# Hybrid encoder layer: two attention groups, output mixing, gated FFN

A Trainium2 kernel in raw Bass, and a series of changes to it. Each change is traced through the code, then its result is given.

Five engine streams run in one block through setup, normalisation, projection, attention, mixing and FFN; `phase_end` drains an engine and waits for `phase_done` at `5 * k`. Each fp32 operand of `product` is split into a float32r high part, copied by ACT, and a low part, subtracted by Pool or DVE, and `product` issues three matmuls on the parts into one PSUM bank. A projection works through nine pairs of column blocks with products in `bank[slot]` and head means in `bank[4 + slot]`; attention pipelines its query tiles with lags of one to four steps; the FFN adds its down products into `y` through four alternating banks. Between engines only semaphores give order: most counters rise once per finished item and are awaited at that item's running number.

## The inputs

The reference program's inputs, by name, type and shape:

~~~text
x_prompt: float32 [1, 1024, 1024]
x_sample: float32 [1, 512, 1024]
meta_tokens: float32 [16, 1024]
t5_table: float32 [32, 8]
norm1_g: float32 [1, 1024]
w_in: float32 [1, 1024, 2304]
qn_a_g: float32 [1, 64]
kn_a_g: float32 [1, 64]
rpb_a: float32 [1, 8, 15, 31]
qn_b_g: float32 [1, 64]
kn_b_g: float32 [1, 64]
sink_b: float32 [1, 8]
outn_a_g: float32 [1, 512]
outn_b_g: float32 [1, 512]
w_out: float32 [1, 1024, 1024]
norm2_g: float32 [1, 1024]
w_gate: float32 [1, 1024, 2816]
w_up: float32 [1, 1024, 2816]
w_down: float32 [1, 2816, 1024]
~~~

## The kernel

This version passes the check below. Parts that the changes do not touch are left out, as marked.

~~~python
from contextlib import ExitStack
import numpy as np
import concourse.bass as bass
from concourse import mybir
F32 = mybir.dt.float32
F32R = mybir.dt.float32r
ALU = mybir.AluOpType
ACT = mybir.ActivationFunctionType
P = 128
D = 1024
KT = D // P
SEG = 512
NSEG = 3
NA = 8
HD = 64
META = 16
FF = 2816
NF = FF // P
GRID = 64
SCALE = HD ** -0.5
EPS = 1e-6
WIN = 384
MK = META + 2
KEYS = MK + WIN
SLOTS = NA + 4
SEG_TILES = SEG // P
GEO = {"prompt": (16, 8), "sample": (8, 16)}
NT = {"prompt": 8, "sample": 4}
SEGS = {"prompt": (0, 1), "sample": (2,)}
PAD_A = 32
LEN_A = 800
LEN_BM = 144
LEN_B = 656
REL_M = 271
REL_B = 767
LEN_T5 = REL_M + REL_B
MASKED = -1e30
STEP = {"prompt": 3, "sample": 4}
PT_SET = {"prompt": 0, "sample": 12}
PT_CHUNKS = 29
PHASES = [("prompt", "A"), ("prompt", "B"), ("sample", "A"), ("sample", "B")]
def kind_of_tile(t, nt):
    return 0 if t == 0 else 2 if t == nt - 1 else 1
def base_of_tile(t, nt):
    return min(max(t - 1, 0), nt - 3)
def hybrid_encoder_layer(nc, x_prompt, x_sample, meta_tokens, t5_table, norm1_g, w_in, qn_a_g, kn_a_g,
# ... lines 47 to 51 left out
    BASE, END = 16512, 229344
# ... lines 53 to 59 left out
        def __init__(self, offset):
            self.offset = offset
# ... lines 62 to 154 left out
    line_a_dram = nc.dram_tensor("line_a_dram", [6, NA, LEN_A], F32, kind="Internal").ap()
    line_b_dram = nc.dram_tensor("line_b_dram", [3, NA, LEN_B], F32, kind="Internal").ap()
    table_a = nc.dram_tensor("table_a", [2, 3, NA, P, WIN], F32, kind="Internal").ap()
    table_b = nc.dram_tensor("table_b", [3, NA, P, KEYS], F32, kind="Internal").ap()
    with ExitStack() as ctx:
        bank = [ctx.enter_context(nc.psum_tensor(f"bank{i}", [P, 512], F32)) for i in range(8)]
        def sem(name):
            return ctx.enter_context(nc.semaphore(name))
# ... lines 163 to 263 left out
        stored = sem("stored")
        def wait(eng, s, v):
            if not isinstance(v, int) or v > 0:
                eng.wait_ge(s, v)
        def waits_apart(eng, *waits):
            for s, v in waits:
                wait(eng, s, v)
            eng.sem_inc(passed[eng.engine], 1)
        def phase_end(eng, k):
            eng.drain().then_inc(phase_done, 1)
            eng.wait_ge(phase_done, 5 * k)
        def product(pe, out, lhs, rhs, start, stop):
            pe.matmul(out, lhs[0], rhs[0], start=start, stop=False, skip_group_check=True)
            pe.matmul(out, lhs[0], rhs[1], start=False, stop=False, skip_group_check=True)
            return pe.matmul(out, lhs[1], rhs[0], start=False, stop=stop, skip_group_check=True)
        def f32(ap):
            return ap.bitcast(F32)
        END_OF = {}
# ... lines 282 to 285 left out
        def norm_tiles(g):
            first = 0 if g == 0 else 5 + 4 * (g - 1)
            src = x_of["sample"] if g == 2 else x_of["prompt"]
            t0 = 0 if g == 2 else g * SEG
            tiles = [(first + i, P, i * P, src[t0 + i * P:t0 + (i + 1) * P, :]) for i in range(4)]
            if g == 0:
                tiles.append((first + 4, META, SEG, meta_tokens[:, :]))
            return tiles
        def pairs(eng, body):
            with eng.Fori(0, 4) as i:
                body(i, "q", i)
            with eng.Fori(0, 4) as i:
                body(i + 4, "kv", i)
            body(8, "kvb", 0)
        def columns(kind, slot, i):
            if kind == "q":
                return i * P + (0 if slot == 0 else 1536)
            if kind == "kv":
                return i * P + (512 if slot == 0 else 1024)
            return 2048 if slot == 0 else 2176
        def normed_number(g, kind, slot, i):
            return 13 * g + (2 * i + slot if kind == "q" else i + 8 if kind == "kv" else 12)
        def v_number(g, kind, i):
            return 5 * g + (i if kind == "kv" else 4)
        def units(g, kind, slot):
            u = [(0, SEG, bank[slot], bank[4 + slot])]
            if g == 0 and kind != "q":
                u.append((SEG, META, bank[2 + slot], bank[5]))
            return u
        def v_turns(g, kind):
            v = raw[1]
            if kind == "kvb" or g == 2:
                return [(v[:, t * P:(t + 1) * P], P, bank[6], t * P) for t in range(4)]
            return [(v[:, t * 64:(t + 1) * 64], 64, bank[6 + t // 4], (t % 4) * P) for t in range(8)]
# ... lines 320 to 352 left out
        class Att:
            def __init__(self, a):
# ... lines 355 to 360 left out
                self.qs = qs[self.seq]
            def tile(self, p, hh, t):
                return TILE0[self.a] + (2 * p + hh) * self.nt + t
            def head(self, p, hh):
                return 8 * self.a + 2 * p + hh
            def staged(self, p, hh):
                return 10 * self.a + 2 * p + hh
# ... lines 368 to 393 left out
            def pt_out(self, hh, t):
                first = PT_SET[self.seq] * hh + t + STEP[self.seq] * base_of_tile(t, self.nt)
                step = STEP[self.seq]
                return [x[:, first:first + 2 * step + 1:step, :] for x in (pth, ptl)]
            def tiles_of_block(self, b):
                return [t for t in range(self.nt) if base_of_tile(t, self.nt) <= b < base_of_tile(t, self.nt) + 3]
# ... lines 400 to 424 left out
            def v_of(self, p, hh):
                col = (p * 2 + hh) * HD if self.group == "A" else (p // 2) * HD + 512
                return [v[:, 0:self.nt, bass.ds(col, HD)] for v in (vh, vl)]
            def v_stage(self, hh):
                first = 4 * hh if self.seq == "sample" else 0
                return [v[:, first:first + self.nt, :] for v in (vsh, vsl)]
# ... lines 431 to 436 left out
        def bias_count(a, p, hh):
            return 16 * ((5 if hh == 0 else 4) * a + p + 1)
        def steps(eng, at_, step):
            def body(p, before):
                for hh in range(2):
                    for t in range(at_.nt):
                        step(p, hh, t, True, hh == 1 or before)
# ... lines 444 to 448 left out
        def back(at_, p, hh, t, lag, now, before):
            if t >= lag:
                return (p, hh, t - lag) if now else None
            if not before:
                return None
            return (p, 0, t - lag + at_.nt) if hh == 1 else (p - 1, 1, t - lag + at_.nt)
        def head_before(p, hh):
            return (p, 0) if hh == 1 else (p - 1, 1)
        def mix_tile(i, slot):
            flat = qm[:, :, :, :].rearrange("p g k c -> p g (k c)")
            seg = flat[:, bass.ds(i // 2, 1), :].rearrange("p o (k c) -> p (o k) c", k=KT)
            return seg[:, :, bass.ds((i % 2) * 2 * P + slot * P, P)]
        def wrapped(p):
            return p % 4
        UP_BANKS = [bank[5], bank[3], bank[4]]
        def down_bank(t, half):
            return [bank[3], bank[4], bank[6], bank[7]][2 * (t % 2) + half]
        blk = ctx.enter_context(nc.Block())
        @blk.sync
        def _(sp):
            with nc.allow_non_contiguous_dma("bias rows of 31 and per-head gains"):
# ... lines 470 to 485 left out
                for q, seq in enumerate(("prompt", "sample")):
                    R, W = GEO[seq]
# ... lines 488 to 517 left out
            def lay_out_a(q):
                R, W = GEO["prompt" if q == 0 else "sample"]
# ... lines 520 to 545 left out
            def attention_loads(a):
                A = Att(a)
# ... lines 548 to 550 left out
                def load(p, hh):
                    dst, src = A.bias_load(p, hh)
                    sp.dma_start(dst, src).then_inc(bias_in[hh], 16)
                def room(p, hh):
                    if A.group == "A":
                        sp.wait_ge(bias_ready, 9 * (a // 2) + 2 * p + hh + 2)
                    else:
                        sp.wait_ge(maxed, A.tile(p, hh, A.nt - 1) + 1)
# ... lines 559 to 612 left out
        def _(pool):
            pool.memset(line_a[:, :], 0.0).then_inc(line_zero, 1)
            phase_end(pool, END_OF["setup"])
            def project(g):
                def weight_lo(it):
                    for slot in range(2):
                        pool.wait_ge(w_hi, 18 * g + it * 2 + slot + 1)
                        pool.tensor_tensor(wl[slot][:, :, :], wraw[slot][:, :, :], f32(wh[slot][:, :, :]),
                                           ALU.subtract).then_inc(w_lo, 1)
                def body(it, kind, i):
                    if kind != "kvb":
                        weight_lo(it + 1)
                weight_lo(0)
                pairs(pool, body)
                phase_end(pool, END_OF[f"proj{g}"])
            def attention(a):
                A = Att(a)
# ... lines 630 to 632 left out
                def stage(p, hh):
                    waits_apart(pool, (q_hi, A.staged(p, hh) + 1))
                    for src, hi, lo in A.q_parts(wrapped(p), hh):
                        op = pool.tensor_tensor(lo, src, f32(hi), ALU.subtract)
                    op.then_inc(q_lo, 1)
                    pool.wait_ge(q_lo, A.staged(p, hh) + 1)
# ... lines 639 to 653 left out
                def step(p, hh, t, now, before):
                    b = back(A, p, hh, t, 1, now, before)
                    if b:
                        m = A.tile(*b)
                        if b[2] == 0:
                            waits_apart(pool, (inv_done, m + 1), (m_turned, A.head(b[0], b[1]) - 1))
                        else:
                            waits_apart(pool, (inv_done, m + 1))
                        pool.tensor_scalar(pmeta[:, b[1], b[2] * META:(b[2] + 1) * META],
                                           logit[:, b[2] % 4, 0:META], rinv[:, b[1], b[2]:b[2] + 1], None,
                                           ALU.mult).then_inc(meta_kept, 1)
                    if now and t == 2 and hh == 1:
                        pool.wait_ge(meta_kept, m + 1)
                        stage(p + 1, 0)
                    if now and t == nt - 2:
# ... lines 669 to 672 left out
                    if now and t == nt - 1:
                        h = A.head(p, hh)
                        waits_apart(pool, (o_done, h))
                        col = (p * 2 + hh) * HD if A.group == "A" else (p // 2) * HD + 512
                        for src, dst in ((vmh, bdh), (vml, bdl)):
# ... lines 678 to 702 left out
            with pool.Fori(0, 6) as i:
                for slot in range(2):
                    waits_apart(pool, (ms_hi, i * 2 + slot + 1))
                    pool.tensor_tensor(msl[slot][:, :, :], mix_tile(i, slot), f32(msh[slot][:, :, :]),
                                       ALU.subtract).then_inc(ms_lo, 1)
            phase_end(pool, END_OF["mix"])
            phase_end(pool, END_OF["mnorm"])
            def ffn(f, first):
                for rw, hi, lo, s_hi, s_lo in ((graw, gh, gl, gate_hi, gate_lo), (uraw, uh, ul, up_hi, up_lo),
                                               (draw, dh, dl, down_hi, down_lo)):
                    pool.wait_ge(s_hi, f + 1)
                    pool.tensor_tensor(lo[:, :, :], rw[:, :, :], f32(hi[:, :, :]), ALU.subtract).then_inc(s_lo, 1)
# ... lines 715 to 717 left out
        def _(act):
            phase_end(act, END_OF["setup"])
            def norm(g):
                tiles = norm_tiles(g)
                def evac(m, rows, c0):
                    for b in range(2):
                        act.wait_ge(turned, 2 * m + b + 1)
# ... lines 725 to 737 left out
                phase_end(act, END_OF[f"norm{g}"])
            def weight_hi(g, it, slot, free):
                act.wait_ge(w_in_sem[slot], 16 * (9 * g + it + 1))
                if free:
                    act.wait_ge(mm_done, 18 * g + it * 2 + slot - 1)
                act.activation(wh[slot][:, :, :], wraw[slot][:, :, :], ACT.Copy).then_inc(w_hi, 1)
            def project(g):
                sq, rt = sq_of[g // 2], rt_of[g // 2]
                for slot in range(2):
                    weight_hi(g, 0, slot, g > 0)
                def body(it, kind, i):
                    normed_slots = (0, 1) if kind == "q" else (0,)
                    j0 = normed_number(g, kind, 0, i)
                    for slot in range(2):
                        us = units(g, kind, slot)
                        act.wait_ge(mm_done, 18 * g + it * 2 + slot + 1)
                        act.wait_ge(normed, j0)
                        if slot in normed_slots:
                            for u0, w, b, _ in us:
                                act.activation(raw[slot][:, u0:u0 + w], b[:, 0:w], ACT.Copy)
                                op = act.activation(sq[slot][:, u0:u0 + w], b[:, 0:w], ACT.Square)
                            op.then_inc(squared, 1)
                        else:
                            act.wait_ge(v_turned, v_number(g, kind, i))
                            src, dst = us[0][2][:, 0:SEG], raw[1][:, 0:SEG]
                            if kind == "kv":
                                W = 16 if g == 2 else 8
                                src = src.rearrange("p (r t c) -> p t r c", r=8, c=W)
                                dst = dst.rearrange("p (t r c) -> p t r c", r=8, c=W)
                            op = act.activation(dst, src, ACT.Copy)
                            if g == 0:
                                src = us[1][2][:, 0:META].rearrange("p (o c) -> p o c", o=1)
                                op = act.activation(vtm[:, :].rearrange("p (o c) -> p o c", o=8),
                                                    src.broadcast_to((P, 8, META)), ACT.Copy)
                            op.then_inc(v_copied, 1)
                        if kind != "kvb":
                            weight_hi(g, it + 1, slot, True)
                    for slot in normed_slots:
                        act.wait_ge(mean_done, j0 + slot + 1)
                        if kind != "q":
                            act.wait_ge(k_lo, v_number(g, kind, i))
                        for u0, w, _, mb in units(g, kind, slot):
                            op = act.activation(rt[slot][:, u0:u0 + w], mb[:, 0:w], ACT.Sqrt, bias=eps[:, :])
                        op.then_inc(root_done, 1)
                    if kind != "q":
                        act.wait_ge(v_turned, v_number(g, kind, i) + 1)
                        for src, hi, _ in v_dests(g, kind, i):
                            op = act.activation(hi, src, ACT.Copy)
                        if g == 0:
                            c = 4 * P if kind == "kvb" else i * P
                            op = act.activation(vmh[:, bass.ds(c, P)], bank[5][:, 0:P], ACT.Copy)
                        op.then_inc(v_hi, 1)
                        act.wait_ge(normed, j0 + 1)
                        for x, hi, _, _ in k_parts(g, kind, i):
                            op = act.activation(hi, x, ACT.Copy)
                        op.then_inc(k_hi, 1)
                pairs(act, body)
                phase_end(act, END_OF[f"proj{g}"])
            def attention(a):
                A = Att(a)
                nt = A.nt
                def stage(p, hh, first=False):
                    if not first:
                        waits_apart(act, (scored, A.tile(p - 1, hh, nt - 1) + 1), (o_out, A.head(p - 1, 0)))
                    for src, hi, _ in A.q_parts(wrapped(p), hh):
                        op = act.activation(hi, src, ACT.Copy)
                    op.then_inc(q_hi, 1)
                for hh in range(2):
                    stage(0, hh, True)
                def step(p, hh, t, now, before):
                    if now:
                        n = A.tile(p, hh, t)
                        act.wait_ge(maxed, n + 1)
                        x = logit[:, t % 4, :]
                        act.activation(x, x, ACT.Exp, bias=negm[:, hh, t:t + 1], scale=-1.0,
                                       accum_out=lsum[:, hh, t:t + 1]).then_inc(expd, 1)
                    b = back(A, p, hh, t, 2, now, before)
                    if b:
                        m = A.tile(*b)
                        act.wait_ge(p_turned, m + 1)
                        if t == 2 and before:
                            act.wait_ge(m_turned, A.head(*head_before(p, hh)) + 1)
                        last_block = base_of_tile(b[2], nt) + 2
                        ago = 1 if A.seq == "prompt" else 2
                        wait(act, pv_done, m - b[2] + last_block - ago * nt + 1)
                        act.activation(A.pt_out(b[1], b[2])[0],
                                       bank[2 + b[2] % 2][:, 0:WIN].rearrange("p (k c) -> p k c", c=P), ACT.Copy
                                       ).then_inc(p_hi, 1)
                    if t == 2 and before:
                        h = A.head(*head_before(p, hh))
                        act.wait_ge(m_turned, h + 1)
                        rows = META * nt
                        act.activation(pmh[0:rows, :], bank[2][0:rows, WIN:WIN + P], ACT.Copy).then_inc(m_hi, 1)
                    if t == A.last and before:
                        hp = head_before(p, hh)
                        waits_apart(act, (o_done, A.head(*hp) + 1))
                        for src, dst in A.o_parts(*hp):
                            op = act.activation(dst, src, ACT.Copy)
                        op.then_inc(o_out, 1)
                    if now and t == 3:
                        h = A.tile(p, hh, 0)
                        waits_apart(act, (pv_done, h if A.seq == "prompt" else h - nt))
                        for dst, src in zip(A.v_stage(hh), A.v_of(p, hh)):
                            op = act.activation(dst, src, ACT.Copy)
                        op.then_inc(v_staged, 1)
                    if now and t == 2 and hh == 1:
                        stage(p + 1, 0)
                    if now and t == nt - 1 and hh == 1:
                        stage(p + 1, 1)
                steps(act, A, step)
                phase_end(act, END_OF[f"att{a}"])
# ... lines 849 to 859 left out
                act.activation(woraw[k % 2][:, :], woraw[k % 2][:, :], ACT.Copy,
                               scale=out_gain[:, k:k + 1]).then_inc(wo_scaled, 1)
                act.wait_ge(wo_scaled, k + 1)
                act.activation(woh[:, k, :], woraw[k % 2][:, :], ACT.Copy).then_inc(wo_hi, 1)
            def mix_hi(i, slot, first=False):
                if not first:
                    act.wait_ge(mix_mm, (i - 1) * 4 + slot * 2 + 2)
                act.activation(msh[slot][:, :, :], mix_tile(i, slot), ACT.Copy).then_inc(ms_hi, 1)
                if not first or slot:
                    act.wait_ge(o_sum, i * 2 + slot)
                act.activation(osq[:, :, :], mix_tile(i, slot), ACT.Square).then_inc(o_sq, 1)
                act.wait_ge(o_ss, i * 2 + slot + 1)
                if not first:
                    act.wait_ge(mix_add, (i - 1) * 4 + slot * 2 + 2)
                act.activation(group_rms[slot][:, :], bank[6][:, 0:2], ACT.Sqrt, bias=eps[:, :], scale=2.0 / D
                               ).then_inc(o_root, 1)
            def mix_ss(i, slot, first=False):
                tile_ = i * 2 + slot
                if not first:
# ... lines 879 to 904 left out
            def split_hi(rw, hi, s_in, s_mm, used, f, s_hi):
                act.wait_ge(s_in, (f + 1) * 16)
                if used is not None:
                    act.wait_ge(s_mm, used)
                act.activation(hi[:, :, :], rw[:, :, :], ACT.Copy).then_inc(s_hi, 1)
            split_hi(graw, gh, gate_in, gate_mm, None, 0, gate_hi)
            def ffn(f, first, last):
                split_hi(uraw, uh, up_in, up_mm, None if first else f * 3, f, up_hi)
                for u in range(3):
                    act.wait_ge(gate_mm, f * 3 + u + 1)
                    if not first:
                        act.wait_ge(act_lo, (f - 1) * 3 + u + 1)
                    act.activation(act_f[:, u * SEG:(u + 1) * SEG], bank[u][:, :], ACT.Silu
                                   ).then_inc(silu_done, 1)
                if not last:
                    split_hi(graw, gh, gate_in, gate_mm, f * 3 + 3, f + 1, gate_hi)
                split_hi(draw, dh, down_in, down_mm, None if first else f * 24, f, down_hi)
                for u in range(3):
                    act.wait_ge(act_done, f * 3 + u + 1)
                    if not first:
                        act.wait_ge(down_mm, f * 24)
                    act.activation(acth[:, u * SEG:(u + 1) * SEG], act_f[:, u * SEG:(u + 1) * SEG], ACT.Copy
                                   ).then_inc(act_hi, 1)
# ... lines 928 to 932 left out
        def _(dve):
# ... lines 934 to 946 left out
            def norm(g):
                tiles = norm_tiles(g)
                dve.wait_ge(g_in, 16 * (g + 1))
                def evac(m, rows, c0):
                    for b in range(2):
                        dve.wait_ge(turned_hi, 2 * m + b + 1)
                        src = bank[2 * (m % 2) + b][:, 0:4 * rows].rearrange("p (k c) -> p k c", c=rows)
                        sl = (slice(None), slice(4 * b, 4 * b + 4), slice(c0, c0 + rows))
                        dve.tensor_tensor(htl[sl], src, f32(hth[sl]), ALU.subtract).then_inc(turned_lo, 1)
                for k, (m, rows, c0, _) in enumerate(tiles):
                    dve.wait_ge(rms_done, m + 1)
# ... lines 958 to 960 left out
                    dve.scalar_tensor_tensor(out=x, in0=x, scalar=rms[0:rows, m:m + 1], in1=g1[g][0:rows, :],
                                             op0=ALU.mult, op1=ALU.mult).then_inc(xn_done, 1)
                    if k:
                        evac(*tiles[k - 1][:3])
                evac(*tiles[-1][:3])
                phase_end(dve, END_OF[f"norm{g}"])
            def project(g):
                sq, rt = sq_of[g // 2], rt_of[g // 2]
                def body(it, kind, i):
                    for slot in (0, 1) if kind == "q" else (0,):
                        j = normed_number(g, kind, slot, i)
                        us = units(g, kind, slot)
                        dve.wait_ge(root_done, j + 1)
                        for u0, w, _, _ in us:
                            op = dve.reciprocal(rt[slot][:, u0:u0 + w], rt[slot][:, u0:u0 + w])
                        op.then_inc(recip_done, 1)
                        dve.wait_ge(recip_done, j + 1)
                        for u0, w, _, _ in us:
                            if kind == "q":
                                out = qm[:, g, bass.ds(i + 4 * slot, 1), :].rearrange("p o c -> p (o c)")
                                gain = gains[:, 2 * slot:2 * slot + 1]
                            else:
                                out = rt[slot][:, u0:u0 + w]
                                gain = gains[:, 1:2] if kind == "kv" else gains[:, 3:4]
                            op = dve.scalar_tensor_tensor(out=out, in0=raw[slot][:, u0:u0 + w], scalar=gain,
                                                          in1=rt[slot][:, u0:u0 + w], op0=ALU.mult, op1=ALU.mult)
                        op.then_inc(normed, 1)
                    if kind != "q":
                        dve.wait_ge(v_hi, v_number(g, kind, i) + 1)
                        for src, hi, lo in v_dests(g, kind, i):
                            op = dve.tensor_tensor(lo, src, f32(hi), ALU.subtract)
                        if g == 0:
                            c = 4 * P if kind == "kvb" else i * P
                            op = dve.tensor_tensor(vml[:, bass.ds(c, P)], bank[5][:, 0:P],
                                                   f32(vmh[:, bass.ds(c, P)]), ALU.subtract)
                        op.then_inc(v_lo, 1)
                        dve.wait_ge(k_hi, v_number(g, kind, i) + 1)
                        for x, _, lo, native in k_parts(g, kind, i):
                            op = dve.tensor_tensor(lo, x, f32(native), ALU.subtract)
                        op.then_inc(k_lo, 1)
                pairs(dve, body)
                phase_end(dve, END_OF[f"proj{g}"])
            def attention(a):
                A = Att(a)
# ... lines 1005 to 1015 left out
                def biases(p, hh):
                    if A.group == "B":
                        dve.wait_ge(bias_in[hh], bias_count(a, p, hh))
                        col = sink[:, bass.ds(p * 2 + hh, 1)].rearrange("p (k o) -> p k o", k=1)
                        dve.tensor_copy(bias[hh][:, :, META:META + 1], col.broadcast_to((P, 3, 1)))
                        dve.memset(bias[hh][:, :, META + 1:MK], MASKED).then_inc(bias_full, 1)
                        dve.wait_ge(bias_full, 8 * (a // 2) + p * 2 + hh + 1)
                    else:
                        dve.wait_ge(bias_ready, 9 * (a // 2) + p * 2 + hh + 1)
                def double_q(p, hh):
                    dve.wait_ge(q_hi, A.staged(p, hh) + 1)
                    own, other = (slice(64 * e, 64 * e + 64) for e in (hh, 1 - hh))
                    q = A.qs[hh][0]
                    dve.tensor_copy(q[other, :], q[own, :]).then_inc(q_dup, 1)
                for hh in range(2):
                    double_q(0, hh)
                def step(p, hh, t, now, before):
                    b = back(A, p, hh, t, 1, now, before)
                    if b:
                        m = A.tile(*b)
                        dve.wait_ge(expd, m + 1)
                        dve.reciprocal(rinv[:, b[1], b[2]:b[2] + 1], lsum[:, b[1], b[2]:b[2] + 1]
                                       ).then_inc(inv_done, 1)
                    if now:
                        n = A.tile(p, hh, t)
                        if t == 0:
                            biases(p, hh)
                        waits_apart(dve, (scored, n + 1), (p_turned, n - 3), (meta_kept, n - 3))
                        dve.tensor_tensor_reduce(logit[:, t % 4, :], bank[t % 2][:, 0:KEYS],
                                                 bias[hh][:, kind_of_tile(t, nt), :], -1.0, 3e38,
                                                 ALU.add, ALU.min, negm[:, hh, t:t + 1]).then_inc(maxed, 1)
                    if b:
                        dve.wait_ge(inv_done, m + 1)
                        x = logit[:, b[2] % 4, MK:KEYS]
                        dve.tensor_scalar(x, x, rinv[:, b[1], b[2]:b[2] + 1], None, ALU.mult
                                          ).then_inc(scaled, 1)
                    if t == 3 and before:
                        rows = META * nt
                        dve.wait_ge(m_hi, A.head(*head_before(p, hh)) + 1)
                        dve.tensor_tensor(pml[0:rows, :], bank[2][0:rows, WIN:WIN + P], f32(pmh[0:rows, :]),
                                          ALU.subtract).then_inc(m_lo, 1)
                    b = back(A, p, hh, t, 3, now, before)
                    if b:
                        dve.wait_ge(p_hi, A.tile(*b) + 1)
# ... lines 1060 to 1077 left out
            for k in range(0, KT, 2):
                wait(dve, wo_lo, k)
                dve.wait_ge(wo_hi, k + 1)
                dve.tensor_tensor(wol[:, k, :], woraw[k % 2][:, :], f32(woh[:, k, :]), ALU.subtract
                                  ).then_inc(wo_lo, 1)
            dve.wait_ge(y_in, 32)
            with dve.Fori(0, 6) as i:
                for slot in range(2):
                    dve.wait_ge(o_sq, i * 2 + slot + 1)
                    dve.tensor_reduce(osum[slot][:, :, :], osq[:, :, :].rearrange("p (g k) c -> p g c k", g=2),
                                      mybir.AxisListType.X, ALU.add).then_inc(o_sum, 1)
                    dve.wait_ge(o_root, i * 2 + slot + 1)
                    dve.reciprocal(group_rms[slot][:, :], group_rms[slot][:, :]).then_inc(o_inv, 1)
# ... lines 1091 to 1113 left out
            def normed2(i, slot, first):
# ... lines 1115 to 1117 left out
                dve.scalar_tensor_tensor(out=xn[slot][:, :],
                                         in0=y[:, bass.ds(tile_, 1), :].rearrange("p o c -> p (o c)"),
                                         scalar=rms[:, bass.ds(tile_, 1)], in1=g2[:, :],
                                         op0=ALU.mult, op1=ALU.mult).then_inc(xn2_done, 1)
            for slot in range(2):
                normed2(0, slot, True)
# ... lines 1124 to 1126 left out
                    normed2(i, slot, False)
            for slot in range(2):
                evac2(5, slot)
            phase_end(dve, END_OF["mnorm"])
            def add_down(f):
                for t in range(12):
                    for half in range(2):
                        dve.wait_ge(down_mm, f * 24 + 2 * t + half + 1)
                        yt = y[:, t, half * 512:half * 512 + 512]
                        dve.tensor_tensor(yt, down_bank(t, half)[:, :], yt, ALU.add).then_inc(y_add, 1)
            def ffn(f, first):
                if not first:
                    add_down(f - 1)
                for u in range(3):
                    dve.wait_ge(up_mm, f * 3 + u + 1)
                    dve.wait_ge(silu_done, f * 3 + u + 1)
                    a_ = act_f[:, u * SEG:(u + 1) * SEG]
                    dve.tensor_tensor(a_, UP_BANKS[u][:, :], a_, ALU.mult).then_inc(act_done, 1)
                for u in range(3):
                    dve.wait_ge(act_hi, f * 3 + u + 1)
                    c = slice(u * SEG, (u + 1) * SEG)
                    dve.tensor_tensor(actl[:, c], act_f[:, c], f32(acth[:, c]), ALU.subtract).then_inc(act_lo, 1)
            ffn(0, True)
            with dve.Fori(1, NF) as f:
                ffn(f, False)
            add_down(NF - 1)
        @blk.tensor
        def _(pe):
# ... lines 1155 to 1161 left out
            def norm(g):
                for m, rows, _, _ in norm_tiles(g):
                    pe.wait_ge(xn_done, m + 1)
                    for b in range(2):
                        wait(pe, turned_lo, 2 * (m - 2) + b + 1)
                        for k in range(4):
                            c = (4 * b + k) * P
                            op = pe.transpose(bank[2 * (m % 2) + b][:, k * rows:(k + 1) * rows],
                                              xt[g][m % 3][0:rows, c:c + P], ident[0:rows, 0:rows])
                        op.then_inc(turned, 1)
                phase_end(pe, END_OF[f"norm{g}"])
            def project(g):
                sq, rt = sq_of[g // 2], rt_of[g // 2]
                def body(it, kind, i):
                    for slot in range(2):
                        n = 18 * g + it * 2 + slot
                        pe.wait_ge(w_lo, n + 1)
                        for u0, w, b, _ in units(g, kind, slot):
                            for k in range(KT):
                                rhs = (hth[:, k, u0:u0 + w], htl[:, k, u0:u0 + w])
                                op = product(pe, b[:, 0:w], (wh[slot][:, k, :], wl[slot][:, k, :]), rhs,
                                             k == 0, k == KT - 1)
                        op.then_inc(mm_done, 1)
                    for slot in range(2):
                        us = units(g, kind, slot)
                        if kind == "q" or slot == 0:
                            j = normed_number(g, kind, slot, i)
                            pe.wait_ge(squared, j + 1)
                            pe.wait_ge(root_done, normed_number(g, kind, 0, i))
                            if g == 0 and kind != "q":
                                pe.wait_ge(v_lo, v_number(g, kind, i))
                            for u0, w, _, mb in us:
                                op = pe.matmul(mb[:, 0:w], head_mean[:, :], sq[slot][:, u0:u0 + w],
                                               start=True, stop=True)
                            op.then_inc(mean_done, 1)
                        else:
                            v = v_number(g, kind, i)
                            waits_apart(pe, (v_copied, v + 1), (v_lo, v))
                            for src, rows, b, c0 in v_turns(g, kind):
                                op = pe.transpose(b[0:rows, c0:c0 + P], src, ident[:, :])
                            if g == 0:
                                pe.wait_ge(root_done, normed_number(g, kind, 0, i) + 1)
                                op = pe.transpose(bank[5][:, 0:P], vtm[:, :], ident[:, :])
                            op.then_inc(v_turned, 1)
                pairs(pe, body)
                phase_end(pe, END_OF[f"proj{g}"])
            def attention(a):
                A = Att(a)
                nt = A.nt
                pe.wait_ge(q_zero, a // 2 + 1)
                def step(p, hh, t, now, before):
                    if now:
                        n = A.tile(p, hh, t)
                        if t == 0:
                            pe.wait_ge(q_lo, A.staged(p, hh) + 1)
                            pe.wait_ge(q_dup, A.staged(p, hh) + 1)
                        wait(pe, maxed, n - 1)
                        S = bank[t % 2]
                        win, met = A.k_window(p, hh, t)
                        for j in range(2):
                            q = A.qs[hh][j][:, t * P:(t + 1) * P]
                            pe.matmul(S[:, MK:KEYS], q, win, start=(j == 0), stop=False, skip_group_check=True)
                            op = pe.matmul(S[:, 0:MK], q, met, start=False, stop=(j == 1), skip_group_check=True)
                        op.then_inc(scored, 1)
                    b = back(A, p, hh, t, 2, now, before)
                    if b:
                        m = A.tile(*b)
                        pe.wait_ge(scaled, m + 1)
                        wait(pe, p_lo, m - 1)
                        for c in range(3):
                            op = pe.transpose(bank[2 + b[2] % 2][:, c * P:(c + 1) * P],
                                              logit[:, b[2] % 4, MK + c * P:MK + (c + 1) * P], ident[:, :])
                        op.then_inc(p_turned, 1)
                    rows = META * nt
                    if t == 2 and before:
                        hp = head_before(p, hh)
                        h = A.head(*hp)
                        if not now:
                            pe.wait_ge(p_lo, A.tile(hp[0], hp[1], nt - 2) + 1)
                        waits_apart(pe, (meta_kept, A.tile(hp[0], hp[1], nt - 1) + 1), (m_lo, h))
                        pe.transpose(bank[2][0:rows, WIN:WIN + P], pmeta[:, hp[1], 0:rows], ident[:, :]
                                     ).then_inc(m_turned, 1)
                    b = back(A, p, hh, t, 4, now, before)
                    if b:
                        blocks = [x for x in range(nt) if A.tiles_of_block(x)[-1] == b[2]]
                        v = A.v_stage(b[1])
                        for x in blocks:
                            pe.wait_ge(p_lo, A.tile(*b) + 1)
                            if x == 0:
                                pe.wait_ge(v_staged, A.head(b[0], b[1]) + 1)
                                wait(pe, o_out, A.head(b[0], b[1]) - 1)
                            for half, pt, o in A.pv_parts(b[1], x):
                                op = product(pe, o, (v[0][:, x, :], v[1][:, x, :]), pt,
                                             (x, half) in ((0, 0), (3, 1)), False)
                            op.then_inc(pv_done, 1)
                    if t == A.add_meta and before:
                        hp = head_before(p, hh)
                        h = A.head(*hp)
                        waits_apart(pe, (m_lo, h + 1), (vm_ready, h + 1))
                        for x in range(nt):
                            bd = [y_[0:rows, x * HD:(x + 1) * HD] for y_ in (bdh, bdl)]
                            o = bank[4 + 2 * hp[1] + x // 4][0:HD, (x % 4) * P:(x % 4 + 1) * P]
                            op = product(pe, o, bd, (pmh[0:rows, :], pml[0:rows, :]), False, x % 4 == 3)
                        op.then_inc(o_done, 1)
                steps(pe, A, step)
                phase_end(pe, END_OF[f"att{a}"])
# ... lines 1268 to 1274 left out
            for a in (2, 3):
                attention(a)
            pe.wait_ge(wo_lo, KT)
            def mix(i, first):
                for slot in range(2):
                    pe.wait_ge(ms_lo, i * 2 + slot + 1)
                    for half in range(2):
# ... lines 1282 to 1289 left out
                        if half == 0:
                            pe.wait_ge(o_sum, i * 2 + slot + 1)
                            if not (first and slot == 0):
                                pe.wait_ge(o_root, i * 2 + slot)
# ... lines 1294 to 1317 left out
            def gate_or_up(f, first, w, b0, s_lo, s_mm, s_read):
                pe.wait_ge(s_lo, f + 1)
                for u in range(3):
                    if not first:
                        pe.wait_ge(s_read, (f - 1) * 3 + u + 1)
                    if s_mm is up_mm and u and not first:
                        pe.wait_ge(y_add, f * 24 - 6 + u + 2)
                    c = slice(u * SEG, (u + 1) * SEG)
                    for k in range(KT):
# ... lines 1327 to 1329 left out
            def down(f, first):
                pe.wait_ge(down_lo, f + 1)
                pe.wait_ge(act_lo, f * 3 + 3)
                for t in range(12):
                    for half in range(2):
                        if t >= 2 or not first:
                            pe.wait_ge(y_add, f * 24 + 2 * t + half - 3)
                        if t == 0:
                            pe.wait_ge(act_done, f * 3 + half + 2)
                        w = [x[:, 4 * half:4 * half + 4, :].rearrange("p k c -> p (k c)") for x in (dh, dl)]
                        product(pe, down_bank(t, half)[:, :], (acth[:, t * P:(t + 1) * P], actl[:, t * P:(t + 1) * P]),
                                w, True, True).then_inc(down_mm, 1)
            def ffn(f, first, second):
                gate_or_up(f, first, (gh, gl), bank[0:3], gate_lo, gate_mm, silu_done)
                if not first:
                    down(f - 1, second)
                gate_or_up(f, first, (uh, ul), UP_BANKS, up_lo, up_mm, act_done)
# ... lines 1347 to 1351 left out
def shape_constants():
# ... lines 1353 to 1357 left out
    for q, seq in enumerate(("prompt", "sample")):
        R, W = GEO[seq]
# ... lines 1360 to 1382 left out
_INS = ["x_prompt", "x_sample", "meta_tokens", "t5_table", "norm1_g", "w_in", "qn_a_g", "kn_a_g", "rpb_a",
        "qn_b_g", "kn_b_g", "sink_b", "outn_a_g", "outn_b_g", "w_out", "norm2_g", "w_gate", "w_up", "w_down"]
_OUTS = [(1, 1024, 1024), (1, 512, 1024)]
def kernel(**inputs):
# ... lines 1387 to 1394 left out
    for name, a in arrays.items():
        args.append(nc.dram_tensor(name, a.shape, mybir.dt.from_np(a.dtype), kind="ExternalInput").ap())
    for i, shape in enumerate(_OUTS):
        args.append(nc.dram_tensor(f"out_{i}", shape, F32, kind="ExternalOutput").ap())
# ... lines 1399 to 1402 left out
~~~

## The check

Each version is built for the chip and then run in the instruction-level simulator with its race detector on. The run must end, and the outputs must be finite and agree with the reference within bounds. A version can fail by a data race (a PSUM bank conflict among them), a semaphore race, a deadlock, NaN or inf, wrong values, a read of memory that it has not written, or a refusal by the build. The simulator fills memory that was never written with NaN and refuses most reads of bytes that still belong to an earlier tile.

## Change 1, to the kernel above

~~~diff
--- before.py
+++ after.py
@@ -292,7 +292,8 @@
                 tiles.append((first + 4, META, SEG, meta_tokens[:, :]))
             return tiles
         def pairs(eng, body):
-            with eng.Fori(0, 4) as i:
+            body(0, "q", 0)
+            with eng.Fori(1, 4) as i:
                 body(i, "q", i)
             with eng.Fori(0, 4) as i:
                 body(i + 4, "kv", i)
@@ -750,8 +751,11 @@
                     j0 = normed_number(g, kind, 0, i)
                     for slot in range(2):
                         us = units(g, kind, slot)
-                        act.wait_ge(mm_done, 18 * g + it * 2 + slot + 1)
-                        act.wait_ge(normed, j0)
+                        if kind != "kvb":
+                            weight_hi(g, it + 1, slot, True)
+                        else:
+                            act.wait_ge(mm_done, 18 * g + it * 2 + slot + 1)
+                        wait(act, normed, j0 - 1 if kind == "q" and slot == 0 and not isinstance(i, int) else j0)
                         if slot in normed_slots:
                             for u0, w, b, _ in us:
                                 act.activation(raw[slot][:, u0:u0 + w], b[:, 0:w], ACT.Copy)
@@ -770,8 +774,6 @@
                                 op = act.activation(vtm[:, :].rearrange("p (o c) -> p o c", o=8),
                                                     src.broadcast_to((P, 8, META)), ACT.Copy)
                             op.then_inc(v_copied, 1)
-                        if kind != "kvb":
-                            weight_hi(g, it + 1, slot, True)
                     for slot in normed_slots:
                         act.wait_ge(mean_done, j0 + slot + 1)
                         if kind != "q":
@@ -866,7 +868,7 @@
                     act.wait_ge(mix_mm, (i - 1) * 4 + slot * 2 + 2)
                 act.activation(msh[slot][:, :, :], mix_tile(i, slot), ACT.Copy).then_inc(ms_hi, 1)
                 if not first or slot:
-                    act.wait_ge(o_sum, i * 2 + slot)
+                    waits_apart(act, (o_sum, i * 2 + slot))
                 act.activation(osq[:, :, :], mix_tile(i, slot), ACT.Square).then_inc(o_sq, 1)
                 act.wait_ge(o_ss, i * 2 + slot + 1)
                 if not first:
~~~

The change peels the first "q" pair out of the loop in `pairs`, moves ACT's `weight_hi` ahead of each slot's evacuation, loosens one `normed` wait, and routes an `o_sum` wait through `waits_apart`. Two things are to be checked: whether the next products into `bank[slot]` still follow ACT's reads of it, and whether `normed` at `j0 - 1` covers the last reads of `raw[0]`.

For pair `it`, `weight_hi(g, it + 1, slot, True)` waits for `mm_done` at `18 * g + it * 2 + slot + 1`, the number the evacuation used to await, so the evacuation still follows its products. `w_hi`, and with it Pool's `w_lo`, now rises before ACT reads `bank[slot]`. PE's body, however, passes `pe.wait_ge(squared, j + 1)` for every normed slot and `(v_copied, v + 1)` for slot 1 of "kv" before it reaches the products of `it + 1`. Each increment sits on the slot's last evacuating instruction, and the Trainium skill's PSUM page calls ScalarE's queue strict FIFO. The bank has been read.

`normed` rises once per slot, so `j0` (13g + 2i) counts both slots of every earlier "q" pair. `j0 - 1` serves only slot 0 with a loop register, i = 1 to 3. It is reached by the `scalar_tensor_tensor` numbered `j0 - 2`, which reads `raw[0]` for the preceding "q" pair. Slot 1 still waits for `j0` before the Sqrts rewrite `rt`. `waits_apart` issues the same `o_sum` wait and then increments a counter.

Verdict: it passes the check.

Result: the version passed the check.

## Change 2, to the kernel above

~~~diff
--- before.py
+++ after.py
@@ -866,7 +866,7 @@
                     act.wait_ge(mix_mm, (i - 1) * 4 + slot * 2 + 2)
                 act.activation(msh[slot][:, :, :], mix_tile(i, slot), ACT.Copy).then_inc(ms_hi, 1)
                 if not first or slot:
-                    act.wait_ge(o_sum, i * 2 + slot)
+                    waits_apart(act, (o_sum, i * 2 + slot))
                 act.activation(osq[:, :, :], mix_tile(i, slot), ACT.Square).then_inc(o_sq, 1)
                 act.wait_ge(o_ss, i * 2 + slot + 1)
                 if not first:
@@ -1172,38 +1172,50 @@
                 phase_end(pe, END_OF[f"norm{g}"])
             def project(g):
                 sq, rt = sq_of[g // 2], rt_of[g // 2]
-                def body(it, kind, i):
-                    for slot in range(2):
-                        n = 18 * g + it * 2 + slot
-                        pe.wait_ge(w_lo, n + 1)
-                        for u0, w, b, _ in units(g, kind, slot):
-                            for k in range(KT):
-                                rhs = (hth[:, k, u0:u0 + w], htl[:, k, u0:u0 + w])
-                                op = product(pe, b[:, 0:w], (wh[slot][:, k, :], wl[slot][:, k, :]), rhs,
-                                             k == 0, k == KT - 1)
-                        op.then_inc(mm_done, 1)
-                    for slot in range(2):
-                        us = units(g, kind, slot)
-                        if kind == "q" or slot == 0:
-                            j = normed_number(g, kind, slot, i)
-                            pe.wait_ge(squared, j + 1)
-                            pe.wait_ge(root_done, normed_number(g, kind, 0, i))
-                            if g == 0 and kind != "q":
-                                pe.wait_ge(v_lo, v_number(g, kind, i))
-                            for u0, w, _, mb in us:
-                                op = pe.matmul(mb[:, 0:w], head_mean[:, :], sq[slot][:, u0:u0 + w],
-                                               start=True, stop=True)
-                            op.then_inc(mean_done, 1)
-                        else:
-                            v = v_number(g, kind, i)
-                            waits_apart(pe, (v_copied, v + 1), (v_lo, v))
-                            for src, rows, b, c0 in v_turns(g, kind):
-                                op = pe.transpose(b[0:rows, c0:c0 + P], src, ident[:, :])
-                            if g == 0:
-                                pe.wait_ge(root_done, normed_number(g, kind, 0, i) + 1)
-                                op = pe.transpose(bank[5][:, 0:P], vtm[:, :], ident[:, :])
-                            op.then_inc(v_turned, 1)
-                pairs(pe, body)
+                def products(it, kind, i, slot):
+                    pe.wait_ge(w_lo, 18 * g + it * 2 + slot + 1)
+                    for u0, w, b, _ in units(g, kind, slot):
+                        for k in range(KT):
+                            rhs = (hth[:, k, u0:u0 + w], htl[:, k, u0:u0 + w])
+                            op = product(pe, b[:, 0:w], (wh[slot][:, k, :], wl[slot][:, k, :]), rhs,
+                                         k == 0, k == KT - 1)
+                    op.then_inc(mm_done, 1)
+                def after(kind, i, slot, first=False):
+                    if kind == "q" or slot == 0:
+                        j = normed_number(g, kind, slot, i)
+                        pe.wait_ge(squared, j + 1)
+                        if not (first and g == 0):
+                            pe.wait_ge(root_done, j - 1 if kind == "q" and not first else
+                                       normed_number(g, kind, 0, i))
+                        if g == 0 and kind != "q":
+                            pe.wait_ge(v_lo, v_number(g, kind, i))
+                        for u0, w, _, mb in units(g, kind, slot):
+                            op = pe.matmul(mb[:, 0:w], head_mean[:, :], sq[slot][:, u0:u0 + w],
+                                           start=True, stop=True)
+                        op.then_inc(mean_done, 1)
+                    else:
+                        v = v_number(g, kind, i)
+                        waits_apart(pe, (v_copied, v + 1), (v_lo, v))
+                        for src, rows, b, c0 in v_turns(g, kind):
+                            op = pe.transpose(b[0:rows, c0:c0 + P], src, ident[:, :])
+                        if g == 0:
+                            pe.wait_ge(root_done, normed_number(g, kind, 0, i) + 1)
+                            op = pe.transpose(bank[5][:, 0:P], vtm[:, :], ident[:, :])
+                        op.then_inc(v_turned, 1)
+                def pair(it, kind, i, before, first=False):
+                    products(it, kind, i, 0)
+                    if before:
+                        after(*before, 1)
+                    products(it, kind, i, 1)
+                    after(kind, i, 0, first)
+                pair(0, "q", 0, None, True)
+                with pe.Fori(1, 4) as i:
+                    pair(i, "q", i, ("q", i - 1))
+                pair(4, "kv", 0, ("q", 3))
+                with pe.Fori(1, 4) as i:
+                    pair(i + 4, "kv", i, ("kv", i - 1))
+                pair(8, "kvb", 0, ("kv", 3))
+                after("kvb", 0, 1)
                 phase_end(pe, END_OF[f"proj{g}"])
             def attention(a):
                 A = Att(a)
~~~

The change reorders PE's `project` so that one pair's slot-1 follow-up runs between the next pair's products, and routes ACT's `o_sum` wait through `waits_apart`. Two things are to be checked: whether `root_done` at `j - 1` covers the Sqrt read of the mean bank being rewritten, and whether every wait in the new order can be met by ACT, Pool and DVE without a cycle.

A "q" mean goes to `bank[4 + slot]`, so for i above 0 the mean numbered j = 13g + 2i + slot overwrites what Sqrt number j - 2 reads; at i = 0 no Sqrt of this projection has read the bank. ACT raises `root_done` once per normed slot in that order, so count `j - 1` means that Sqrt j - 2 is done; Sqrt j - 1 reads the other bank. "kv" keeps `normed_number(g, kind, 0, i)`, which covers every earlier Sqrt. The wait is dropped only for `first and g == 0`, where no Sqrt precedes.

PE now runs slot 0's `after`, slot 0's products of `it + 1`, then slot 1's `after`. ACT's slot loop issues both evacuations and both calls of `weight_hi(g, it + 1, slot, True)` before it waits on any mean, and those calls need `mm_done` of pair `it` and their weight load. So `w_lo` for the early products does not depend on slot 1's `after`. That `after` needs `squared` or `v_copied` from the same slot loop, `v_lo` of the pair before, and Sqrts whose means PE has already issued. In a "q" pair ACT's last Sqrt and DVE's last `normed` come behind it. No wait points forward, and the 18 products, 13 means and 5 V turns keep their counting order.

Verdict: it passes the check.

Result: the version passed the check.

## Change 3, on top of change 2

~~~diff
--- before.py
+++ after.py
@@ -292,7 +292,8 @@
                 tiles.append((first + 4, META, SEG, meta_tokens[:, :]))
             return tiles
         def pairs(eng, body):
-            with eng.Fori(0, 4) as i:
+            body(0, "q", 0)
+            with eng.Fori(1, 4) as i:
                 body(i, "q", i)
             with eng.Fori(0, 4) as i:
                 body(i + 4, "kv", i)
@@ -750,8 +751,11 @@
                     j0 = normed_number(g, kind, 0, i)
                     for slot in range(2):
                         us = units(g, kind, slot)
-                        act.wait_ge(mm_done, 18 * g + it * 2 + slot + 1)
-                        act.wait_ge(normed, j0)
+                        if kind != "kvb":
+                            weight_hi(g, it + 1, slot, True)
+                        else:
+                            act.wait_ge(mm_done, 18 * g + it * 2 + slot + 1)
+                        wait(act, normed, j0 - 1 if kind == "q" and slot == 0 and not isinstance(i, int) else j0)
                         if slot in normed_slots:
                             for u0, w, b, _ in us:
                                 act.activation(raw[slot][:, u0:u0 + w], b[:, 0:w], ACT.Copy)
@@ -770,8 +774,6 @@
                                 op = act.activation(vtm[:, :].rearrange("p (o c) -> p o c", o=8),
                                                     src.broadcast_to((P, 8, META)), ACT.Copy)
                             op.then_inc(v_copied, 1)
-                        if kind != "kvb":
-                            weight_hi(g, it + 1, slot, True)
                     for slot in normed_slots:
                         act.wait_ge(mean_done, j0 + slot + 1)
                         if kind != "q":
~~~

The change peels the first "q" pair out of the loop in `pairs`, moves ACT's `weight_hi` ahead of each slot's evacuation, and loosens the slot-0 `normed` wait. Two things are to be checked: whether PE's reordered products write `bank[slot]` only after ACT has read it, and whether `normed` at `j0 - 1` covers all earlier reads of `raw[0]`.

On PE, slot 0's `after` for pair `it` stands between slot 1's products of `it` and slot 0's products of `it + 1`. It holds at `pe.wait_ge(squared, j + 1)`, which ACT raises on slot 0's last Square. Slot 1's `after` stands before slot 1's products of `it + 1` and holds at `squared` for "q" or `(v_copied, v + 1)` for "kv", raised on slot 1's last evacuating instruction. So `w_hi` and `w_lo` may rise before the evacuation, yet neither `bank[0]` nor `bank[1]` is rewritten before ACT has read it. `weight_hi` itself waits for `mm_done` at `18 * g + it * 2 + slot + 1`, when PE has finished with the old `wh[slot]`.

`normed` rises once per slot. For g = 0 and i = 1, `j0` is 2 and slot 0 waits for 1: the `scalar_tensor_tensor` of pair 0, slot 0, which reads `raw[0]`. For i = 3 it waits for 5, reached by pair 2, slot 0. The peeled pair, whose i is an integer, waits for the full `j0`. `sq[0]` is free too, because ACT has already waited for the preceding mean through `mean_done`. Slot 1 waits for `j0` before any Sqrt rewrites `rt`.

Verdict: it passes the check.

Result: the version passed the check.

## Change 4, to the kernel above

~~~diff
--- before.py
+++ after.py
@@ -866,7 +866,7 @@
                     act.wait_ge(mix_mm, (i - 1) * 4 + slot * 2 + 2)
                 act.activation(msh[slot][:, :, :], mix_tile(i, slot), ACT.Copy).then_inc(ms_hi, 1)
                 if not first or slot:
-                    act.wait_ge(o_sum, i * 2 + slot)
+                    waits_apart(act, (o_sum, i * 2 + slot))
                 act.activation(osq[:, :, :], mix_tile(i, slot), ACT.Square).then_inc(o_sq, 1)
                 act.wait_ge(o_ss, i * 2 + slot + 1)
                 if not first:
@@ -1133,7 +1133,7 @@
                     for half in range(2):
                         dve.wait_ge(down_mm, f * 24 + 2 * t + half + 1)
                         yt = y[:, t, half * 512:half * 512 + 512]
-                        dve.tensor_tensor(yt, down_bank(t, half)[:, :], yt, ALU.add).then_inc(y_add, 1)
+                        dve.tensor_tensor(yt, bank[6 + half][:, :], yt, ALU.add).then_inc(y_add, 1)
             def ffn(f, first):
                 if not first:
                     add_down(f - 1)
~~~

The change makes DVE's `add_down` read `bank[6 + half]` in place of `down_bank(t, half)`, and routes ACT's `o_sum` wait through `waits_apart`. Two things are to be checked: whether the bank read for each `t` and `half` is the one PE's `down` filled for that `down_mm` count, and whether the `y_add` waits order PE's next write of each bank after its read.

PE's `down` writes `down_bank(t, half)`, which is `bank[3 + half]` for even t and `bank[6 + half]` for odd t, and raises `down_mm` once per product. The add for f = 0, t = 0, half = 0 waits for `down_mm` at 1. That product lies in `bank[3]`, but DVE now reads `bank[6]`, which PE fills with its third product, t = 1, half = 0. Count 1 says nothing of the third product, and `if t >= 2 or not first:` lets PE issue the first four products without any `y_add` wait. DVE's read and PE's write of `bank[6]` are unordered. The Trainium skill's PSUM page calls two engines on one bank and quadrant at once a collision that corrupts reads.

The later waits fit no better. `f * 24 + 2 * t + half - 3` is the count of the add two t earlier, right for a bank used every second t. At t = 3, half = 0 PE waits for 3 adds, while the fifth add, t = 2, also reads `bank[6]`. The tiles of `y` at even t would also get wrong sums, but values are compared only after the run; the conflict comes at the first add.

Verdict: it fails with a data race.

Result: the version failed with a data race.

~~~text
PsumBankConflict: PSUM bank conflict (core 0): DVE READ(bank6) and the earlier PE WRITE(bank6) both use PSUM bank 6, partitions 0-31, and nothing orders them: the earlier instruction is PE instruction #5329 and engine DVE is only synchronized with PE instructions through #5323. Two engines may not access one 2048-byte PSUM bank within the same 32-partition quadrant at the same time, reads included and whether or not their bytes overlap (here partitions 0-127 on PE and 0-127 on DVE): the bank is one single-ported RAM per partition and the hardware does not arbitrate. On trn2 the NEFF runs to completion and NRT reports TRAINIUM_NC_ERROR_TYPE_PSUM_COLLISION (NRT_EXEC_COMPLETED_WITH_ERR, code 1004), a colliding read can return corrupted data and a colliding Activation or DVE write is mostly dropped; measured for every pairing of a PE write, an Activation read or write and a DVE read or write in one block, clean across quadrants and across banks. Order the two with a semaphore wait, or put them on different banks. (neuron-cc's scheduler fences such pairs, in a pass concourse does not run; Tile serializes the accesses to each PSUM bank.)
[cut]
~~~

## Change 5, to the kernel above

~~~diff
--- before.py
+++ after.py
@@ -866,7 +866,7 @@
                     act.wait_ge(mix_mm, (i - 1) * 4 + slot * 2 + 2)
                 act.activation(msh[slot][:, :, :], mix_tile(i, slot), ACT.Copy).then_inc(ms_hi, 1)
                 if not first or slot:
-                    act.wait_ge(o_sum, i * 2 + slot)
+                    waits_apart(act, (o_sum, i * 2 + slot))
                 act.activation(osq[:, :, :], mix_tile(i, slot), ACT.Square).then_inc(o_sq, 1)
                 act.wait_ge(o_ss, i * 2 + slot + 1)
                 if not first:
@@ -1141,7 +1141,7 @@
                     dve.wait_ge(up_mm, f * 3 + u + 1)
                     dve.wait_ge(silu_done, f * 3 + u + 1)
                     a_ = act_f[:, u * SEG:(u + 1) * SEG]
-                    dve.tensor_tensor(a_, UP_BANKS[u][:, :], a_, ALU.mult).then_inc(act_done, 1)
+                    dve.tensor_tensor(a_, bank[3 + u][:, :], a_, ALU.mult).then_inc(act_done, 1)
                 for u in range(3):
                     dve.wait_ge(act_hi, f * 3 + u + 1)
                     c = slice(u * SEG, (u + 1) * SEG)
@@ -1238,7 +1238,7 @@
                         h = A.head(*hp)
                         if not now:
                             pe.wait_ge(p_lo, A.tile(hp[0], hp[1], nt - 2) + 1)
-                        waits_apart(pe, (meta_kept, A.tile(hp[0], hp[1], nt - 1) + 1), (m_lo, h))
+                        waits_apart(pe, (scaled, A.tile(hp[0], hp[1], nt - 1) + 1), (m_lo, h))
                         pe.transpose(bank[2][0:rows, WIN:WIN + P], pmeta[:, hp[1], 0:rows], ident[:, :]
                                      ).then_inc(m_turned, 1)
                     b = back(A, p, hh, t, 4, now, before)
~~~

The change makes DVE's gating multiply read `bank[3 + u]`, makes PE wait on `scaled` instead of `meta_kept` before transposing `pmeta`, and routes ACT's `o_sum` wait through `waits_apart`. Two things are to be checked: whether `bank[3 + u]` holds the up product counted by `up_mm` for that `u`, and whether `scaled` implies that Pool's writes of `pmeta` have finished.

PE's up call is given `UP_BANKS`, that is `bank[5]`, `bank[3]`, `bank[4]`. For u = 0 DVE waits for `up_mm` at `f * 3 + 1` and now reads `bank[3]`, the bank of u = 1. This is a fault, but it lies in the FFN, which every engine reaches only after the attention phases, and there the other place breaks first.

`pmeta` is written by Pool, one 16-column piece per tile, each raising `meta_kept`. Pool's write and DVE's scaling both start from `inv_done` at `m + 1`, so they run side by side, and `scaled` counts DVE's work alone. Take the first prompt head, tiles 0 to 7, transposed at `t == 2` of the next head. PE now waits for `scaled` at 8, after `pe.wait_ge(scaled, m + 1)` in the same step has already asked for 9. DVE issues scaling 8 behind its wait `(meta_kept, n - 3)` with n = 9, which covers 6 pieces, tiles 0 to 5. Nothing covers tiles 6 and 7, columns 96 to 127 of `pmeta[:, hp[1], 0:rows]`. PE's transpose can read them while Pool is still writing: a data race.

Verdict: it fails with a data race.

Result: the version failed with a data race.

~~~text
RaceCondition: Single-core race (core 0)
READ(pmeta_118) without proper synchronization with prior op WRITE(pmeta_118) which is Pool instruction #60, but this READ is only synchronized with Pool instructions through #59.
Prior Instruction I-825 :  PL TensorScalarPtr out=[dt.float32@pmeta_118_set+96:[[256, 128], [1, 16]]] in=[dt.float32@logit_117_set+804:[[1608, 128], [1, 16]], dt.float32@rinv_129_set+6:[[16, 128], [1, 1]]] op0=AluOpType.mult reverse0=False op1=AluOpType.bypass reverse1=False apply_transpose=False is_tensor_scalar_addr=False is_scalar_tensor_tensor=False is_tensor_tensor_scan=False negate_second_output=False  update:S[meta_kept]++1
[cut]
~~~
